# A change to a kernel

A Trainium2 kernel in raw Bass. Each change is traced through the code before it is run; then its result is given, and at the end why.

## The inputs

From the reference program:

~~~python
D_MODEL = 2048
BATCH = 1
SEQ = 256
DEPTH = 1
HEAD_DIM = 128
BRANCH_W = D_MODEL // 2
N_BRANCH = 3
NSA_HEADS = BRANCH_W // HEAD_DIM
NSA_KV_HEADS = NSA_HEADS // 4
NSA_GROUP = NSA_HEADS // NSA_KV_HEADS
CMP_BLOCK = 32
CMP_STRIDE = 16
SEL_BLOCK = 64
SEL_TOPK = 16
WINDOW = 512
Q_BLOCK = 128
SEL_QCHUNK = 16
SB_HEADS = BRANCH_W // HEAD_DIM
HG_DK = 128
HG_DV = 128
HG_HEADS = BRANCH_W // HG_DV
HG_CHUNK = 64
D_FF = 256 * ((8 * D_MODEL // 3 + 255) // 256)
CONV_W = 3
REL_BUCKETS = 32
REL_MAX_DIST = 128
EPS = 1e-6
NEG = -1e30
TINY = 1e-30
NSA_Q = NSA_HEADS * HEAD_DIM
NSA_KV = NSA_KV_HEADS * HEAD_DIM
NSA_GATE = 3 * NSA_HEADS
SB_W = SB_HEADS * HEAD_DIM
HG_KW = HG_HEADS * HG_DK
HG_VW = HG_HEADS * HG_DV
SPLIT_SIZES = (NSA_Q,) + (NSA_KV,) * 6 + (NSA_GATE,) + (SB_W,) * 3 + (HG_KW, HG_KW, HG_VW, HG_VW, N_BRANCH * D_MODEL)
IN_COLS = sum(SPLIT_SIZES)
N_HEADS = 4
BRANCH_WIDTH = N_HEADS * HEAD_DIM
N_BRANCHES = 4
DIFF_DIM = HEAD_DIM // 2
IDX_HEADS = 16
def setup_inputs(seed=0):
    out = dict(first_inputs(seed))
    for name, value in second_inputs(seed + 1).items():
        if name != "x":
            out[name + "_2"] = value
    return out
def setup_inputs(seed=0):
    import zlib
    import numpy as np
    out = dict(_drawn_inputs(seed))
    spreads = {}
    factors = {'norm_attn': 3.96,
     'nsa_q_gain': 8.0,
     'nsa_k_gain': 8.0,
     'cmp_pos': 8.0,
     'rel_bias': 7.347,
     'hg_norm_gain': 8.0,
     'norm_ffn': 4.158,
     'conv_b': 4.206,
     'diff_lq1_2': 64.0,
     'diff_lk1_2': 6.183,
     'diff_lq2_2': 42.048,
     'diff_lk2_2': 31.096,
     'diff_subln_w_2': 42.788,
     'norm_w_2': 3.713,
     'fox_b_f_2': 8.0}
    for name, (base, spread) in spreads.items():
        noise = np.random.default_rng([zlib.crc32(name.encode()), seed]).standard_normal(out[name].shape)
        drawn = base * np.exp(spread * noise) if base else spread * noise
        out[name] = jnp.asarray(drawn.astype(out[name].dtype))
    for name, factor in factors.items():
        out[name] = (out[name] * factor).astype(out[name].dtype)
    return out
~~~

## The kernel

This version passes the check below. Parts that the changes do not touch are left out, as marked.

~~~python
from contextlib import ExitStack
import math
import concourse.bass as bass
import numpy as np
from concourse import mybir
F32 = mybir.dt.float32
F32R = mybir.dt.float32r
I32 = mybir.dt.int32
ALU = mybir.AluOpType
ACT = mybir.ActivationFunctionType
AX = mybir.AxisListType.X
T = 256
P = 128
D = 2048
KT = D // P
# ... lines 16 to 31 left out
RING = 4
# ... lines 33 to 39 left out
BLK = BT * P
# ... lines 41 to 48 left out
N_O = 16
# ... lines 50 to 69 left out
B_O2 = B_Y2 + 4 * N_Y2
N_BLOCKS = B_O2 + N_O
# ... lines 72 to 92 left out
    if isinstance(n, int) and n in (B_V0 - 2, B_V0 - 1):
# ... lines 94 to 117 left out
def build(nc, wstream, xT_d, const_d, vec_d, tab_d, hot_d, out):
# ... lines 119 to 123 left out
    with ExitStack() as ctx:
# ... lines 125 to 135 left out
        def small(name, cols, dt=F32):
# ... lines 137 to 140 left out
        whi = [at(f"whi{i}", [P, BLK], o_hi + i * BLK * 4, F32R) for i in range(RING)]
        wlo = [at(f"wlo{i}", [P, BLK], o_raw + i * BLK * 4, F32R) for i in range(RING)]
        HX = at("HX", [P, 2 * KT, T], o_hh, F32R)
        HH, HL = HX[:, 0:KT, :], HX[:, KT:2 * KT, :]
        XR = at("XR", [P, KT, T], o_hh)
        A = at("arena", [P, 92, T], o_ar)
# ... lines 147 to 149 left out
        XV = [[at(f"XV{i}{j}", [P, 8, P], o_ar + a * TILE, F32R) for j, a in enumerate(two)] for i, two in enumerate(((8, 72), (12, 16)))]
        XT1 = A[:, 8:24, :]
        XT2 = A[:, 0:16, :]
# ... lines 153 to 169 left out
        XG = [XT, A[:, 72:88, :], GL[:, :].rearrange("p (k t) -> p k t", t=T), XT2]
        U_STEP = (16, 32, 36)
        UX = [at(f"UX{i}", [P, KT + d, T], o_ar + a * TILE, F32R) for i, (a, d) in enumerate(zip((40, 24, 8), U_STEP))]
        UH = [u[:, 0:KT, :] for u in UX]
        UL = [u[:, d:d + KT, :] for u, d in zip(UX, U_STEP)]
        NM = [XG[0], XG[1], A[:, 60:76, :], A[:, 40:56, :]]
# ... lines 176 to 182 left out
        btile = [small(f"btile{i}", SEG) for i in range(2)]
        rstd = small("rstd", T)
# ... lines 185 to 198 left out
        gring = [[SCR[:, 3072 + i * T:3072 + (i + 1) * T] for i in range(4)],
                 [A[:, 56, :], A[:, 57, :], gates[:, :], vc[:, :]]]
        assert top[0] <= nc.sbuf_usable_end, (top[0], nc.sbuf_usable_end)
        sqsum, sqt = gates, vc
        def C(c, n=P):
            return cst[:, c:c + n]
# ... lines 205 to 211 stand in the diff
        def early_bank(r, j):
            if r == 0:
                return gps[j % 8][:, :] if j % 8 < 2 else M[:, (1, 2, 3, 4, 0, 5)[j % 8 - 2], :]
            return gps[(use((0, B_UP, B_B)[r]) + j) % 2][:, :] if j % 6 < 2 else M[:, j % 6 - 1, :]
        def y_banks(u):
            return M[:, 2 * (u % 2):2 * (u % 2) + 2, :]
        def down_bank(c):
            return gps[c][:, :] if c < 2 else M[:, c - 2, :]
        def halves(bank):
# ... lines 221 to 227 stand in the diff
 bias_in0 bias_in1
 sb_q sb_z sb_lg sb_lm sb_r sb_a sb_am sb_o sb_out
 hg_ln hg_k hg_kq hg_kl hg_d xv hg_x0 hg_x1 hg_x2 hg_s hg_a hg_c hg_cc
 hg_o hg_ge hg_out
 o_h o_l y_second g_sig y_done y2_out y2_sum mg_h mg_l x_back x_saved
 c_id f_exp f_act f_hi f_lo dn_tile xd_done x2_saved x2_back
 z_sig fox_mm tm_c fs_ln fs_ls fs_lb fs_bias
 ik_copied ix_s ix_r ix_acc lam_p lam_e
 y_f y_h y_l out_done
 att_s att_logit att_max att_exp att_p att_pt att_ptc att_o att_out
 head_sq sum_hi head_ss head_rstd""".split()
# ... lines 239 to 246 left out
        class Step:
            def __init__(self, eng, sem):
                self.eng, self.sem, self.n, self.it, self.per = eng, sem, 0, 0, 0
            def mark(self, ins):
                ins.then_inc(self.sem, 1)
                self.n += 1
                return ins
            def hold(self):
                self.eng.wait_ge(self.sem, self.n + self.it * self.per)
            def link(self, ins):
                self.mark(ins)
                self.hold()
# ... lines 259 to 328 left out
        def gain(r, c):
            o = (V_ATTN, V_FFN, V_N2, V_FIN)[r]
            return vec[:, o + c:o + c + 1] if isinstance(c, int) else vec[:, bass.ds(c + o, 1)]
# ... lines 332 to 340 left out
        def _(sp):
            def load(n, slot):
                g = group_of(n) if isinstance(n, int) else None
                if g is None:
                    sp.dma_start(raw[slot][:, :], pick(wstream, stream_index(n))).then_inc(raw_in[slot], 16)
                    return
                four, to = fourth(n - g), raw[slot][:, :].rearrange("p (c x) -> p c x", c=4)
                if g == B_V0:
                    sp.dma_start(to[:, 0:2, :], wstream[g - 2:g, :, four].rearrange("c p x -> p c x")).then_inc(v0_sem(slot), 16)
# ... lines 350 to 352 left out
                sp.dma_start(to, src).then_inc(raw_in[slot], 16)
            def reload(n, slot, turn, i, j):
                sp.wait_ge(s["gemm_done"], n + 1)
                load(n + RING, slot)
            def reloads(a, b):
                while a < b:
                    n = 4 if group_of(a + RING) else plain_end(a + RING, b + RING) - RING - a
                    n = min(n, b - a)
                    blocks(sp, a, n, reload)
                    a += n
            def spill(layer, first, u0):
                def body(n, slot, turn, i, j):
                    reload(n, slot, turn, i, j)
                    sp.wait_ge(s["evac_done"], i + (u0 + 1))
                    sp.dma_start(pick(gate_d, i + first), gring[layer][j % 4]).then_inc(gate_out[j % 4], 16)
                return body
            def load_x(a, b, sem):
                sp.dma_start(XT[:, a:b, :], xT_d[:, a:b, :]).then_inc(sem, 16)
            def load_piece(n, k):
                sp.dma_start(raw[n][:, fourth(k)], wstream[n][:, fourth(k)]).then_inc(piece_sem(n, k), 16)
            load_x(0, 2, x_in[0])
            sp.dma_start(vec[:, 0:V_QG], vec_d[:, 0:V_QG]).then_inc(s["gains_in"], 16)
# ... lines 375 to 383 left out
            sp.dma_start(raw[3][:, 0:1024], wstream[3][:, 0:1024]).then_inc(half_in, 16)
            sp.dma_start(raw[3][:, 1024:2048], wstream[3][:, 1024:2048]).then_inc(raw_in[3], 16)
            blocks(sp, 0, RING, reload)
            sp.dma_start(vec[:, V_QG:], vec_d[:, V_QG:]).then_inc(s["const_in"], 16)
            sp.dma_start(cst[:, C_ID:], const_d[:, C_ID:]).then_inc(s["const_in"], 16)
            for n in range(RING, 3 * RING):
                reload(n, n % RING, n // RING, 0, 0)
            reloads(3 * RING, B_WOVEN - RING)
            for n in range(B_WOVEN - RING, B_WOVEN + len(WOVEN) + 1):
                reload(n, n % RING, n // RING, 0, 0)
            reloads(B_WOVEN + len(WOVEN) + 1, B_G)
            blocks(sp, B_G, 2 * N_G, spill(0, 0, use(B_G)))
# ... lines 396 to 406 stand in the diff
            pool.dma_start(tab[0:BK, :], tab_d).then_inc(s["tab_in"], 16)
            pool.dma_start(hot[0:BK, :], hot_d).then_inc(s["tab_in"], 16)
            pool.wait_ge(s["bias_evac"], 1)
            pool.dma_start(row_d, brow[0:N_BROW, 0:SEG]).then_inc(s["row_out"], 16)
            pool.wait_ge(s["row_out"], 16)
            for row in range(N_BROW):
                pool.dma_start(bias_d[row:row + 1, :, 0:SEG], row_d[row:row + 1, :].unsqueeze(1).to_broadcast([1, P, SEG])
                               ).then_inc(s["bias_out"], 16)
                pool.wait_ge(s["bias_out"], 16 * (row + 1))
            def bias(row, i):
                flat = bias_d[row].rearrange("a b -> (a b)")
                flat = flat[0:P * ROWW].rearrange("(p c) -> p c", c=ROWW)
                pool.dma_start(btile[i % 2][:, 0:T], flat[:, 127:127 + T]).then_inc(bias_in[i % 2], 16)
                pool.dma_start(btile[i % 2][:, T:SEG], flat[:, 255:255 + P]).then_inc(bias_in[i % 2], 16)
# ... lines 421 to 425 left out
            def beside(n):
                pool.wait_ge(s["gemm_done"], n)
# ... lines 428 to 438 left out
            for k in range(4):
                beside(B_Y + N_Y + k)
                if k == 0:
                    pool.wait_ge(s["evac_done"], use(B_Y + N_Y))
# ... lines 443 to 446 left out
            for k in range(4):
                pool.wait_ge(s["evac_done"], use(B_O + 4 * k + 4))
# ... lines 449 to 457 left out
            for half, done in enumerate((8, 16)):
# ... lines 459 to 462 left out
            for k in range(3 * HEADS2):
# ... lines 464 to 466 left out
                elif k == 1:
                    pool.wait_ge(s["evac_done"], use(B_Z))
# ... lines 469 to 474 left out
            for i in range(-7, 4 * N_Y2 - 2):
# ... lines 476 to 482 left out
                elif n == 4:
                    pool.dma_start(XT2[:, quarter(k), :], x2_d[:, quarter(k), :]).then_inc(s["x2_back"], 16)
            pool.wait_ge(s["x2_back"], 64)
        @block.tensor
        def _(pe):
            def mm3(ps, w, mh, ml, slot, first, last, **kw):
                pe.matmul(ps, whi[slot][:, w], mh, start=first, stop=False, **kw)
                pe.matmul(ps, whi[slot][:, w], ml, start=False, stop=False, **kw)
                return pe.matmul(ps, wlo[slot][:, w], mh, start=False, stop=last, **kw)
# ... lines 492 to 501 left out
            def cols(t):
                return slice(t * P, (t + 1) * P)
# ... lines 504 to 518 left out
            def project(n0, count, mh, ml, fresh=None):
                u0 = use(n0)
                def body(n, slot, turn, i, j):
                    pe.wait_ge(s["lo_ready"], n + 1)
                    u, bank = u0 + i, (u0 + j) % 2
                    if not (isinstance(u, int) and u < 2):
                        pe.wait_ge(s["evac_done"], u - 1)
                    for q in range(4 if fresh else 1):
                        ks = range(4 * q, 4 * q + 4) if fresh else range(KT)
                        if fresh:
                            pe.wait_ge(fresh[0], fresh[1] + q + 1)
                        ins = group(gps[bank][:, :], ks, KT, cols, mh, ml, slot)
                    ins.then_inc(s["gemm_done"], 1)
                blocks(pe, n0, count, body)
            def values(n, fresh=None):
# ... lines 534 to 537 left out
                pe.wait_ge(s["lo_ready"], n + 1)
                if fresh:
                    pe.wait_ge(fresh[0], fresh[1] + b + 1)
                for t in range(2):
                    if b == 0:
                        pe.wait_ge(s["evac_done"], u + t - 1)
                    bank = gps[(u + t) % 2][:, :].rearrange("p (c f) -> p c f", c=4)
# ... lines 545 to 556 left out
                ins.then_inc(s["gemm_done"], 1)
            def branch(n0, x):
                u0 = use(n0)
                def body(n, slot, turn, i, j):
                    pe.wait_ge(s["lo_ready"], n + 1)
                    pe.wait_ge(s["evac_done"], u0 + i - 1)
# ... lines 563 to 565 left out
                    ins.then_inc(s["gemm_done"], 1)
                blocks(pe, n0, N_Y, body)
            def pair(n0, sem, marks, mh, mx, between=None, free=None):
                u0, k0 = use(n0), 0
                pe.wait_ge(s["evac_done"], free or u0 - 1)
                for count, k1 in marks:
                    pe.wait_ge(sem, count)
                    for b in range(2):
                        if k0 == 0:
                            pe.wait_ge(s["lo_ready"], n0 + b + 1)
                            pe.wait_ge(s["evac_done"], free or u0 + b - 1)
                        ins = group(gps[(u0 + b) % 2][:, :], range(k0, k1), KT, cols, mh, mx, (n0 + b) % RING)
                        if k1 == KT:
                            ins.then_inc(s["gemm_done"], 1)
# ... lines 580 to 582 left out
            def hk(k):
                return HH[:, k, :]
            def xk(k):
# ... lines 586 to 599 left out
            def norm_sums(r):
                bank = sums[r]
                if r != 0:
                    pe.wait_ge(s["acc_ready"], r)
# ... lines 604 to 608 left out
                ins.then_inc(s["ss_ready"], 1)
            def early(r, n0, began, count):
                for j in range(began, began + count):
                    n = n0 + j
                    pe.wait_ge(s["lo_ready"], n + 1)
                    if r == 0 and j == 6:
                        pe.wait_ge(s["bias_evac"], 1)
                    if r == 0 and j == 7:
                        pe.wait_ge(s["ln_ready"], 1)
                    if j > (7 if r == 0 else 5):
                        pe.wait_ge(s["evac_done"], use(n0) + j - (7 if r == 0 else 5))
                    ins = group(early_bank(r, j), range(KT), KT, cols, lambda k: UH[r][:, k, :], lambda k: ux(r, k), n % RING)
                    ins.then_inc(s["gemm_done"], 1)
# ... lines 622 to 626 left out
            pe.wait_ge(s["warm_zero"], 1)
            for i in range(N_WARM):
                pe.matmul(M[:, 5, 0:T], A[:, 20, 0:P], A[:, 20, :], start=True, stop=True)
            def piece(n, q):
# ... lines 631 to 633 left out
                for k in range(4 * q, 4 * q + 4) if n == 0 else ():
                    pe.wait_ge(*x_done("xg_l", "x_low", k))
                    ins = mm2(early_bank(0, n), cols(k), UH[0][:, k, :], ux(0, k), n, k == 0, k == KT - 1)
                if q == 3:
                    ins.then_inc(s["gemm_done"], 1)
# ... lines 639 to 646 left out
            ins.then_inc(s["gemm_done"], 1)
# ... lines 648 to 770 left out
            pe.wait_ge(s["evac_done"], use(B_G))
# ... lines 772 to 829 left out
            def down_block(n, slot, turn_, i, j):
                pe.wait_ge(s["lo_ready"], n + 1)
# ... lines 832 to 835 left out
                ins.then_inc(s["gemm_done"], 1)
            for half in range(2):
                n0 = B_DN + half * (N_DN // 2)
                pe.wait_ge(s["lo_ready"], n0 + 1)
                for c in (2, 3, 4, 5, 6, 7, 0, 1) if half == 0 else range(8):
                    if half == 1:
                        pe.wait_ge(s["xd_done"], c + 1)
                    elif c == 0:
                        pe.wait_ge(s["evac_done"], use(B_DN))
# ... lines 845 to 849 left out
                ins.then_inc(s["gemm_done"], 1)
                blocks(pe, n0 + 1, N_DN // 2 - 3, down_block)
                n1 = n0 + N_DN // 2 - 2
                pe.wait_ge(s["lo_ready"], n1 + 1)
                for b, c in ((0, 0), (0, 1), (0, 2), (0, 3), (1, 0), (0, 4), (1, 1), (0, 5), (1, 2), (0, 6), (1, 3), (0, 7),
                             (1, 4), (1, 5), (1, 6), (1, 7)):
                    if b and c == 0:
                        pe.wait_ge(s["lo_ready"], n1 + 2)
# ... lines 858 to 861 left out
                    if b == 0 and c == 7:
                        ins.then_inc(s["gemm_done"], 1)
                    if b and c < 7:
                        ins.then_inc(s["dn_tile"], 1)
                ins.then_inc(s["gemm_done"], 1)
# ... lines 867 to 876 left out
            pe.wait_ge(s["evac_done"], use(B_Z))
# ... lines 878 to 883 left out
            pe.matmul(M[:, 5, 0:2], ones, lam[:, 0:2], start=True, stop=True).then_inc(s["fox_mm"], 1)
# ... lines 885 to 952 left out
            for i in range(4 * N_Y2):
# ... lines 954 to 956 left out
                pe.wait_ge(s["lo_ready"], n + 1)
                if i >= 2:
                    pe.wait_ge(s["y2_out"], i - 1)
                for c in range(4):
                    for k in range(4):
                        kk = 4 * (i // N_Y2) + k
                        ins = mm3(M[:, 2 * (i % 2) + c // 2, (c % 2) * T:(c % 2 + 1) * T], cols(c * 4 + k),
# ... lines 964 to 983 stand in the diff
            f = act.activation
            def split(n, slot, turn):
                if isinstance(n, int) and group_of(n) == B_V0:
                    act.wait_ge(v0_sem(slot), 32)
                act.wait_ge(raw_in[slot], (turn + 1) * 16)
                f(whi[slot][:, :], raw[slot][:, :], ACT.Copy).then_inc(s["hi_ready"], 1)
            def ahead(n, slot, turn):
                s2 = slot + AHEAD
                if isinstance(n, int) and n + AHEAD >= N_BLOCKS:
                    return
                split(n + AHEAD, s2 % RING, turn + s2 // RING)
            def plain(n0, count, take=None):
# ... lines 996 to 999 left out
                blocks(act, n0, count if n0 + count < N_BLOCKS else count - AHEAD, body)
                if n0 + count >= N_BLOCKS:
                    for j in range(count - AHEAD, count):
                        body(n0 + j, (n0 + j) % RING, (n0 + j) // RING, j, j)
            def to_scratch(began):
                def take(n, bank, i, j, it):
                    c = i + began
                    act.wait_ge(s["evac_done"], c + (use(B_G0) + 1))
                    d = SCR[:, c * T:(c + 1) * T] if isinstance(i, int) else SCR[:, bass.ds(c * T, T)]
# ... lines 1009 to 1012 left out
            def advance(count):
                while count:
                    first, end, take = [x for x in stages if x[0] <= at[0] < x[1]][0]
                    n = min(count, end - at[0])
                    plain(at[0], n, take(at[0] - first))
                    at[0] += n
                    count -= n
            def root(r):
                act.preload_act_table_set("sqrt_and_others")
                act.wait_ge(s["ss_ready"], r + 1)
                f(rstd[:, :], sums[r], ACT.Sqrt, bias=cst[:, C_EPS:C_EPS + 1], scale=1.0 / D).then_inc(s["ln_ready"], 1)
            def high(r, k):
                act.wait_ge(s["hp_ready"], 4 * r + k + 1)
                c = slice(4 * k, 4 * k + 4)
                f(HH[:, c, :], NM[r][:, c, :], ACT.Copy).then_inc(s["hh_ready"], 1)
# ... lines 1028 to 1030 left out
            def early(r, n0):
# ... lines 1032 to 1040 left out
                act.wait_ge(s["evac_done"], use(n0 + EARLY[r]))
            act.preload_act_table_set("sqrt_and_others")
            def high_piece(n, q):
                act.wait_ge(piece_sem(n, q), 16)
                f(whi[n][:, fourth(q)], raw[n][:, fourth(q)], ACT.Copy).then_inc(piece_done("hi", n, q)[0], 1)
            def x_high(i):
                f(UH[0][:, i, :], XT[:, i, :], ACT.Identity, scale=gain(0, i)).then_inc(x_done("xg_h", "x_high", i)[0], 1)
# ... lines 1048 to 1062 left out
            for h in range(2):
                act.wait_ge(raw_in[3] if h else half_in, 16)
                c = slice(1024 * h, 1024 * h + 1024)
                f(whi[3][:, c], raw[3][:, c], ACT.Copy).then_inc(half_done("hi", h)[0], 1)
# ... lines 1067 to 1083 left out
            act.wait_ge(s["evac_done"], use(B_SB))
# ... lines 1085 to 1116 left out
            def reversed_tokens(half):
                k = slice(8 * half, 8 * half + 8)
                f(XV[half][0][:, :, :], HH[:, k, T - 1:P - 1:-1], ACT.Copy)
                f(XV[half][1][:, :, :], HL[:, k, T - 1:P - 1:-1], ACT.Copy).then_inc(s["xv"], 1)
# ... lines 1121 to 1164 left out
            act.wait_ge(s["evac_done"], use(B_G))
# ... lines 1166 to 1211 left out
            def operand(n):
                if n == 1:
                    act.wait_ge(s["o_l"], 1)
                if n == 2:
                    act.wait_ge(s["gemm_done"], B_Y + N_Y)
# ... lines 1217 to 1222 left out
            def merged_high(sem, done, mg, i, w):
                act.wait_ge(sem, done)
                f(HH[:, w * i:w * i + w, :], A[:, mg + w * i:mg + w * i + w, :], ACT.Copy).then_inc(s["mg_h"], 1)
# ... lines 1226 to 1352 left out
            for i in range(4 * HEADS2):
# ... lines 1354 to 1362 left out
                if i in (HEADS2 - 1, HEADS2):
                    act.wait_ge(s["evac_done"], use(B_G2))
# ... lines 1365 to 1397 left out
            for h in range(2):
                act.wait_ge(s["ss_ready"], 4 + h)
                f(rstd[:, token_half(h)], M[:, 4 + h, 0:P], ACT.Sqrt, bias=cst[:, C_EPS:C_EPS + 1], scale=1.0 / D
                  ).then_inc(s["ln_ready"], 1)
        @block.vector
        def _(dve):
            me = Step(dve, s["dve_step"])
            tt, ts, stt = dve.tensor_tensor, dve.tensor_scalar, dve.scalar_tensor_tensor
            def split(n, slot, turn):
                dve.wait_ge(s["hi_ready"], n + 1)
                if isinstance(n, int) and n == N_NSA - 1:
                    w = whi[slot][:, :].rearrange("p (k c) -> p k c", c=P)
                    r = raw[slot][:, :].rearrange("p (k c) -> p k c", c=P)
                    tt(w[:, :, 32:56], r[:, :, 0:24], w[:, :, 0:24].bitcast(F32), ALU.subtract).then_inc(s["lo_ready"], 1)
                    return
                tt(wlo[slot][:, :], raw[slot][:, :], whi[slot][:, :].bitcast(F32), ALU.subtract).then_inc(s["lo_ready"], 1)
# ... lines 1414 to 1432 left out
            def to_arena(dst0):
                def take(n, u0, i, j):
                    dve.wait_ge(s["gemm_done"], n + 1)
                    join(tile(i + dst0), gps[(u0 + j) % 2][:, :]).then_inc(s["evac_done"], 1)
                return take
            def woven(n, u0, i, j):
                k = n - B_WOVEN
                if WOVEN[k]:
                    dve.wait_ge(s["gemm_done"], n + 1)
                    join(tile(20 + N_SB1 - 1 + sum(WOVEN[:k])), gps[use(n) % 2][:, :]).then_inc(s["evac_done"], 1)
            def values(group, began):
                def take(n, u0, i, j):
# ... lines 1445 to 1447 left out
                    for t in range(2):
                        if t == 0:
                            dve.wait_ge(s["v_half"], group + 1)
                        else:
                            dve.wait_ge(s["gemm_done"], n + 1)
                        bank, w = gps[(u + t) % 2], slice(t * P, t * P + P)
# ... lines 1454 to 1458 left out
                        dve.tensor_copy(d, src).then_inc(s["evac_done"], 1)
                return take
            def to_gates(n, u0, i, j):
                dve.wait_ge(s["gemm_done"], n + 1)
                join(gates[0:56, :], gps[(u0 + j) % 2][0:56, :]).then_inc(s["evac_done"], 1)
            def to_ring(layer, began):
                def take(n, u0, i, j):
                    dve.wait_ge(s["gemm_done"], n + 1)
# ... lines 1467 to 1472 left out
                    join(gring[layer][r], gps[(u0 + j) % 2][:, :]).then_inc(s["evac_done"], 1)
                return take
            def to_scratch(began):
                def take(n, u0, i, j):
                    dve.wait_ge(s["gemm_done"], n + 1)
# ... lines 1478 to 1481 left out
                    join(d, gps[(u0 + j) % 2][:, :]).then_inc(s["evac_done"], 1)
# ... lines 1483 to 1495 left out
            def advance(count):
                while count:
                    first, end, take = [x for x in stages if x[0] <= at[0] < x[1]][0]
                    n = min(count, end - at[0])
                    plain(at[0], n, use(at[0]), take(at[0] - first))
                    at[0] += n
                    count -= n
            def factor(r):
                dve.wait_ge(s["ln_ready"], r + 1)
                dve.reciprocal(rstd[:, :], rstd[:, :]).then_inc(s["rstd_ready"], 1)
                dve.wait_ge(s["rstd_ready"], r + 1)
            def fold(d, a, done):
                tt(d[:, 0:a, :], d[:, 0:a, :], d[:, a:2 * a, :], ALU.add).then_inc(s["sq_sum"], 1)
                if a > 1:
                    dve.wait_ge(s["sq_sum"], done)
            def normed(r, k, sem):
                c = slice(4 * k, 4 * k + 4)
                if r == 0:
                    for i in range(4 * k, 4 * k + 4):
                        ins = stt(NM[0][:, i, :], XT[:, i, :], gain(0, i), rstd[:, :], ALU.mult, ALU.mult)
                    ins.then_inc(sem, 1)
                    return
                tt(NM[r][:, c, :], XG[r][:, c, :], rstd[:, :].unsqueeze(1).to_broadcast([P, 4, T]), ALU.mult).then_inc(sem, 1)
            def low(r, k):
                dve.wait_ge(s["hh_ready"], 4 * r + k + 1)
                c = slice(4 * k, 4 * k + 4)
                tt(HL[:, c, :], NM[r][:, c, :], HH[:, c, :].bitcast(F32), ALU.subtract).then_inc(s["h_ready"], 1)
# ... lines 1523 to 1525 left out
            def pick_tiles(view, c):
                return view[:, c, :] if isinstance(c, slice) else pick_tile(view, c)
            def early(r, n0, take):
                if r:
                    ahead(n0, n0 % RING, n0 // RING)
                if r == 2:
                    dve.wait_ge(s["sq_ready"], 6)
                    for i, a in enumerate((4, 2, 1)):
# ... lines 1534 to 1536 left out
                for j in range(EARLY[r]):
                    dve.wait_ge(s["gemm_done"], n0 + j + 1)
                    d = A[:, early_tile(j) if r == 0 else j, :] if take is None else btile[j % 2][:, 0:T]
                    me.link(join(d, early_bank(r, j)))
                    tt(d, d, rstd[:, :], ALU.mult).then_inc(s["evac_done"], 1)
# ... lines 1542 to 1547 left out
                    if take:
                        take(j)
                    if j in LOW_AT[r]:
                        low(r, LOW_AT[r].index(j))
                    if j in NORM_AT[r]:
                        normed(r, NORM_AT[r].index(j), s["hp_ready"])
            def square_up(r, x, i):
# ... lines 1555 to 1561 stand in the diff
                    ins.then_inc(s["xg_ready"], 1)
            def no_squares():
                dve.memset(sqt[:, :], 0.0)
                me.mark(dve.memset(sqsum[:, :], 0.0))
            def summed(r):
                me.hold()
                tt(sqsum[:, :], sqsum[:, :], sqt[:, :], ALU.add).then_inc(s["acc_ready"], 1)
# ... lines 1569 to 1573 left out
            dve.memset(A[:, 20, :], 0.0).then_inc(s["warm_zero"], 1)
            dve.memset(ones, 1.0)
            dve.memset(cst[:, C_EPS:C_EPS + 1], EPS).then_inc(s["ones_in"], 1)
            dve.wait_ge(s["gains_in"], 16)
            def low_piece(n, q):
                dve.wait_ge(*piece_done("hi", n, q))
                c = fourth(q)
                tt(wlo[n][:, c], raw[n][:, c], whi[n][:, c].bitcast(F32), ALU.subtract).then_inc(piece_done("lo", n, q)[0], 1)
            def x_low(i):
                dve.wait_ge(*x_done("xg_h", "x_high", i))
                stt(UL[0][:, i, :], XT[:, i, :], gain(0, i), UH[0][:, i, :].bitcast(F32), ALU.mult, ALU.subtract
                    ).then_inc(x_done("xg_l", "x_low", i)[0], 1)
            for q in range(4):
                x_low(4 * q)
                x_low(4 * q + 1)
                low_piece(0, q)
                x_low(4 * q + 2)
                x_low(4 * q + 3)
# ... lines 1592 to 1596 left out
            for h in range(2):
                dve.wait_ge(*half_done("hi", h))
                c = slice(1024 * h, 1024 * h + 1024)
                tt(wlo[3][:, c], raw[3][:, c], whi[3][:, c].bitcast(F32), ALU.subtract).then_inc(half_done("lo", h)[0], 1)
            def add_squares(k):
# ... lines 1602 to 1604 left out
                tt(SQ[0][:, 0:4, :], SQ[0][:, 0:4, :], SQ[0][:, 4 * k:4 * k + 4, :], ALU.add).then_inc(s["sq_sum"], 1)
# ... lines 1606 to 1655 left out
            dve.wait_ge(s["gemm_done"], B_WOVEN + len(WOVEN))
# ... lines 1657 to 1684 left out
            def nsa_logits(h):
# ... lines 1686 to 1692 left out
                stt(sc[:, 16:23], M[:, 0, T + 16:T + 23], SCALE, bt[:, T + 31:SEG:16], ALU.mult, ALU.add).then_inc(s["att_logit"], 1)
# ... lines 1694 to 1699 left out
                ts(st[:, 0:6], st[:, 16:22], -1.0, None, ALU.mult).then_inc(s["att_max"], 1)
# ... lines 1701 to 1713 left out
            dve.wait_ge(s["evac_done"], use(B_HG))
            ts(tiles(20, 28), tiles(20, 28), SCALE, None, ALU.mult).then_inc(s["sb_q"], 1)
# ... lines 1716 to 1726 left out
            for h in range(HEADS):
# ... lines 1728 to 1732 left out
                if h in (4, 6):
                    t = h // 2 - 2
                    dve.wait_ge(s["gemm_done"], B_HG + 24)
# ... lines 1736 to 1753 left out
            for lv in range(8):
# ... lines 1755 to 1761 left out
                if lv == 7:
                    mask = C(C_GT).bitcast(I32).unsqueeze(1).to_broadcast([P, HEADS, P])
                    me.link(dve.copy_predicated(by_head(AA1), mask, by_head(AA0)))
                    tt(by_head(AA0), by_head(AA0), C(C_LE).unsqueeze(1).to_broadcast([P, HEADS, P]), ALU.mult).then_inc(s["hg_a"], 1)
# ... lines 1766 to 1773 left out
                else:
                    tt(ks(m), ks(m), firsts(HK, m), ALU.mult)
                    tt(qs(m), qs(m), seconds(HQ, m), ALU.mult).then_inc(s["hg_x2"], 1)
                    me.link(tt(seconds(HF, m), seconds(HF, m), seams(m), ALU.add))
# ... lines 1778 to 1781 left out
                if lv == 0:
                    dve.wait_ge(s["hg_d"], 1)
                    for aa, b in ((AA0, 2), (AA1, 4)):
                        ins = tt(by_head(aa), by_head(M[:, b:b + 2, :].rearrange("p a b -> p (a b)")),
                                 ident.unsqueeze(1).to_broadcast([P, HEADS, P]), ALU.mult)
# ... lines 1787 to 1799 left out
            def lookup(t, i, n):
                return t[:, bass.ds(i * T, n)] if not isinstance(i, int) else t[:, i * T:i * T + n]
            def branch(first, mg, tmp, gate, began=0, sigs=0):
                def take(n, u0, i, j):
# ... lines 1804 to 1807 left out
                    both = tt(y2, y2, banks[:, :, 0:T], ALU.add)
                    if first:
                        me.link(both)
                        tt(d, y, g, ALU.mult).then_inc(s["evac_done"], 1)
                    else:
                        both.then_inc(s["evac_done"], 1)
                        dve.wait_ge(s["evac_done"], u0 + i + 1)
                        dve.wait_ge(s["g_sig"], sigs + (began + i) // 2 + 1)
                        me.link(tt(y, y, g, ALU.mult))
                        tt(d, d, y, ALU.add).then_inc(s["y_done"], 1)
                return take
            def merged_low(done, mg, i, w):
                dve.wait_ge(s["mg_h"], done)
                tt(HL[:, w * i:w * i + w, :], A[:, mg + w * i:mg + w * i + w, :],
# ... lines 1822 to 1828 stand in the diff
                    bank = gps[(u0 + j) % 2]
                    me.link(tt(d, d, bank[:, T:2 * T], ALU.add))
                    tt(d, d, bank[:, 0:T], ALU.add).then_inc(s["evac_done"], 1)
                    dve.wait_ge(s["evac_done"], u0 + i + 1)
                    square_up(r, d, i)
                return take
# ... lines 1835 to 1843 left out
            dve.wait_ge(s["evac_done"], use(B_Y + N_Y))
# ... lines 1845 to 1865 left out
            blocks(dve, B_O, N_O - RING, take_split, me, 3)
            for i in range(N_O - RING, N_O - 1):
                n = B_O + i
                take_split(n, n % RING, n // RING, i, i)
            take(B_UP - 1, use(B_O), N_O - 1, N_O - 1)
            early_low(1, 4 + KT, N_O - 1)
            plain(B_UP - 1, 1)
            dve.wait_ge(s["x_saved"], 64)
            def taps(u, i, j, pair):
                product = btile[j % 2][:, 0:T]
                v0 = V_CONV + 4 * i
                col = (lambda k: vec[:, bass.ds(v0 + k, 1)]) if not isinstance(i, int) else (lambda k: vec[:, v0 + k:v0 + k + 1])
                c = cbuf[:, (j // 2) % 2, j % 2, :]
                dve.wait_ge(s["c_id"], i + 1)
                me.link(stt(c[:, 1:T], product[:, 0:T - 1], col(1), c[:, 1:T], ALU.mult, ALU.add))
                stt(c[:, 2:T], product[:, 0:T - 2], col(0), c[:, 2:T], ALU.mult, ALU.add).then_inc(s["f_taps"], 1)
# ... lines 1882 to 1898 left out
            with dve.Fori(EARLY[1] // 4, N_UP // 4) as it:
                me.it, me.per, me.n = it, 6, began - EARLY[1] // 4 * 6
                for j in range(4):
                    dve.wait_ge(s["gemm_done"], it * 4 + (B_UP + j + 1))
                    join(btile[j % 2][:, 0:T], gps[(u0 + j) % 2][:, :]).then_inc(s["evac_done"], 1)
                    ahead(it * 4 + (B_UP + j), (B_UP + j) % RING, it + (B_UP + j) // RING)
                    dve.wait_ge(s["evac_done"], it * 4 + (u + j + 1))
# ... lines 1906 to 1909 left out
            def down_tile(half, c):
                if c < 7:
                    dve.wait_ge(s["dn_tile"], 7 * half + c + 1)
                else:
                    dve.wait_ge(s["gemm_done"], B_DN + (half + 1) * (N_DN // 2))
                d, bank = XR[:, 8 * half + c, :], down_bank(c)
                me.link(tt(d, d, bank[:, T:2 * T], ALU.add))
                tt(d, d, bank[:, 0:T], ALU.add).then_inc(s["xd_done"], 1)
# ... lines 1918 to 1956 left out
            tt(lsf[:, 0:8].rearrange("p (t h) -> p t h", t=2), tmv[:, :, 16:20],
               vec[:, V_BF:V_BF + 4].unsqueeze(1).to_broadcast([P, 2, 4]), ALU.add).then_inc(s["fs_ln"], 1)
# ... lines 1959 to 1977 left out
            for h in range(HEADS2):
                o = M[:, h // 2, (h % 2) * T:(h % 2) * T + T]
                fb = foxb(h)
                stt(fb[:, 0:T], o, lsf[:, 36 + h:37 + h], mask[:, 0:T], ALU.add, ALU.add).then_inc(s["fs_bias"], 1)
                stt(fb[:, T:SEG], o[:, 0:P], lsf[:, 32 + h:33 + h], mask[:, T:SEG], ALU.add, ALU.add).then_inc(s["fs_bias"], 1)
            advance(1)
            acc = SCR[:, 768:768 + SEG]
            for h in range(IDX_HEADS):
# ... lines 1986 to 1993 left out
                stt(acc[:, T:SEG], r[:, T:SEG], w0, prev[:, T:SEG], ALU.mult, ALU.add).then_inc(s["ix_acc"], 1)
# ... lines 1995 to 2011 left out
            def logits(i):
# ... lines 2013 to 2030 left out
                ts(st[:, 0:2 * n], st[:, 16:16 + 2 * n], -1.0, None, ALU.mult).then_inc(s["att_max"], 1)
# ... lines 2032 to 2043 left out
            for i in range(4 * HEADS2):
# ... lines 2045 to 2047 left out
                if kind == 2:
                    me.link(ts(st[:, 18:20], st[:, 18:20], lam[:, 9:10], None, ALU.mult))
                for t, w in enumerate((slice(0, T), slice(T, SEG))):
                    ins = ts(E[:, w], E[:, w], st[:, 16 + t:17 + t], None, ALU.mult)
                if kind == 2:
                    me.link(ins)
                    for t, (a, b) in enumerate(((0, T), (T, SEG))):
                        ins = stt(E[:, a:b], E[:, SEG + a:SEG + b], st[:, 18 + t:19 + t], E[:, a:b], ALU.mult, ALU.add)
# ... lines 2056 to 2073 left out
                if i in (3 * HEADS2 + 1, 3 * HEADS2 + 2):
                    b = i - 3 * HEADS2 - 1
                    dve.wait_ge(s["head_rstd"], 4)
                    me.mark(dve.reciprocal(SCR[:, b * 512:b * 512 + 512], SCR[:, b * 512:b * 512 + 512]))
            me.hold()
            me.link(stt(tiles(24, 28), tiles(24, 28), vec[:, V_SUB:V_SUB + 1], SCR[:, 0:1024], ALU.mult, ALU.mult))
            me.link(ts(tiles(24, 28), tiles(24, 28), 1.0 - lambda_init, None, ALU.mult))
# ... lines 2081 to 2087 left out
            def gated(i):
                n, c = i // N_Y2, slice((i % N_Y2) * 1024, (i % N_Y2 + 1) * 1024)
                dve.wait_ge(s["g_sig"], 8 + i + 1)
                dve.wait_ge(s["gemm_done"], B_Y2 + i + 1)
# ... lines 2092 to 2094 left out
                if n:
                    dve.wait_ge(s["y2_out"], i + 1)
                    tt(MG2[:, c], MG2[:, c], tmp2[i % 2], ALU.add).then_inc(s["y2_sum"], 1)
# ... lines 2098 to 2100 left out
            for i in range(3 * N_Y2, 4 * N_Y2):
                gated(i)
                if i > 3 * N_Y2:
                    merged_low(N_Y + i - 3 * N_Y2, 16, i - 3 * N_Y2 - 1, 4)
                if i == 4 * N_Y2 - 1:
                    merged_low(N_Y + N_Y2, 16, N_Y2 - 1, 4)
# ... lines 2107 to 2131 stand in the diff
    return np.where(n < exact, n, np.minimum(big, 31))
def _constants():
    c = np.zeros((P, N_CONST), np.float32)
    i = np.arange(P)
    r, q = i[:, None], i[None, :]
    c[:, C_ID:C_ID + P] = r == q
# ... lines 2138 to 2161 left out
def kernel(**inputs):
# ... lines 2163 to 2165 left out
    stream = np.zeros((N_BLOCKS, P, BLK), np.float32)
# ... lines 2167 to 2200 left out
    def cols(at, v):
        v = v.reshape(-1, P).T
        vec[:, at:at + v.shape[1]] = v
# ... lines 2204 to 2224 left out
    ins = {"wstream": stream, "xT": np.ascontiguousarray(a["x"][0].reshape(T, KT, P).transpose(2, 1, 0)),
           "consts": const, "vecs": vec, "tables": tab, "onehot": hot}
# ... lines 2227 to 2232 left out
~~~

## The check

Each version is built for the chip and then run in the instruction-level simulator with its race detector on. The run must end, and the outputs must be finite and agree with the reference within bounds. A version can fail by a data race, a semaphore race, a deadlock, NaN or inf, wrong values, a read of memory that it has not written, or a refusal by the build. The simulator fills memory that was never written with NaN and refuses most reads of bytes that still belong to an earlier tile.

## Change 1, to the kernel above

~~~diff
--- before.py
+++ after.py
@@ -205,7 +205,8 @@
         ones, ident = ones_r[:, :].bitcast(F32), C(C_ID)
         gps = [ctx.enter_context(nc.psum_tensor(f"gemm{i}", [P, 512], F32)) for i in range(2)]
         M = ctx.enter_context(nc.psum_tensor("mix", [P, 6, 512], F32))
-        OUT_AT = (0, 1, 2, 4, 8, 12, KT)
+        OUT_AT = ((0, 4, 8, 12, KT), (0, 1, 2, 4, 8, 12, KT))
+        LAST = 2
         def token_half(h):
             return slice(h * P, h * P + P)
         sums = [M[:, b, 0:T] for b in (5, 5, 0, 5)]
@@ -221,7 +222,7 @@
             return bank.rearrange("p (c t) -> p t c", c=2)
         names = """gains_in ones_in const_in tab_in bias_rows bias_evac row_out bias_out
  sq_ready sq_sum acc_ready xg_ready xg_h xg_l f_taps hp_ready rstd_ready ss_ready ln_ready fin_out hh_ready h_ready
- fin_sq warm_zero hi_ready lo_ready hi_piece lo_piece x_high x_low gemm_done evac_done
+ fin_tile fin_sq warm_zero hi_ready lo_ready hi_piece lo_piece x_high x_low gemm_done evac_done
  act_step dve_step g0_sig
  nsa_qk blk_f blk_h blk_l gelu_act gelu_dve
  cmp_ready cmp_mm v_half gexp gate_ready
@@ -396,11 +397,12 @@
             reloads(B_G0, B_G2)
             blocks(sp, B_G2, 4 * N_G, spill(1, 2 * N_G, use(B_G2)))
             blocks(sp, B_Y2, N_BLOCKS - RING - B_Y2, reload)
-            for k, (a, b) in enumerate(zip(OUT_AT, OUT_AT[1:])):
+            pieces = [(h, a, b) for h in range(2) for a, b in zip(OUT_AT[h], OUT_AT[h][1:])]
+            for k, (h, a, b) in enumerate(pieces):
                 sp.wait_ge(s["fin_out"], k + 1)
-                sp.dma_start(out[P * a:P * b, :].rearrange("(k p) t -> p k t", p=P), NM[3][:, a:b, :]
+                sp.dma_start(out[P * a:P * b, token_half(h)].rearrange("(k p) t -> p k t", p=P), NM[3][:, a:b, token_half(h)]
                              ).then_inc(s["out_done"], 16)
-            sp.wait_ge(s["out_done"], (len(OUT_AT) - 1) * 16)
+            sp.wait_ge(s["out_done"], len(pieces) * 16)
         @block.gpsimd
         def _(pool):
             pool.wait_ge(piece_in[1][2], 16)
@@ -964,20 +966,30 @@
                                   YH[:, kk, :], YL[:, kk, :], n % RING, k == 0, k == 3)
                 ins.then_inc(s["gemm_done"], 1)
             pair(B_O2, s["mg_l"], [(N_Y + i + 1, 4 * i + 4) for i in range(N_Y2)], hk, xk)
-            project(B_O2 + 2, N_O - 3, hk, xk)
-            def sum_half(h, squares, first):
-                return pe.matmul(M[:, 4 + h, 0:P], ones, squares[:, token_half(h)], start=first, stop=not first)
-            n = N_BLOCKS - 1
-            pe.wait_ge(s["lo_ready"], n + 1)
-            for k in range(KT):
-                ins = mm3(M[:, 0, 0:T], cols(k), HH[:, k, :], HL[:, k, :], n % RING, k == 0, k == KT - 1)
-            ins.then_inc(s["gemm_done"], 1)
-            pe.wait_ge(s["acc_ready"], 3)
+            project(B_O2 + 2, N_O - 2 - LAST, hk, xk)
+            def half_tile(n, h):
+                slot, bank = n % RING, M[:, 2 * h + n % 2, 0:T]
+                for k in range(KT):
+                    pe.matmul(bank.rearrange("p (c t) -> p c t", c=2), whi[slot][:, cols(k)], HX[:, k::KT, token_half(h)],
+                              start=k == 0, stop=False)
+                    ins = pe.matmul(bank[:, 0:P], wlo[slot][:, cols(k)], HH[:, k, token_half(h)], start=False, stop=k == KT - 1)
+                ins.then_inc(s["fin_tile"], 1)
+            def sum_half(h):
+                if h == 0:
+                    pe.wait_ge(s["acc_ready"], 3)
+                pe.wait_ge(s["fin_sq"], h + 1)
+                pe.matmul(M[:, 4 + h, 0:P], ones, sqsum[:, token_half(h)], start=True, stop=False)
+                pe.matmul(M[:, 4 + h, 0:P], ones, sqt[:, token_half(h)], start=False, stop=False)
+                pe.matmul(M[:, 4 + h, 0:P], ones, btile[0][:, token_half(h)], start=False, stop=True).then_inc(s["ss_ready"], 1)
             for h in range(2):
-                sum_half(h, sqsum, True)
-            for h in range(2):
-                pe.wait_ge(s["fin_sq"], h + 1)
-                sum_half(h, sqt, False).then_inc(s["ss_ready"], 1)
+                for b in range(LAST):
+                    n = N_BLOCKS - LAST + b
+                    if h == 0:
+                        pe.wait_ge(s["lo_ready"], n + 1)
+                    half_tile(n, h)
+                    if h == 1 and b == 0:
+                        sum_half(0)
+            sum_half(1)
         @block.scalar
         def _(act):
             me = Step(act, s["act_step"])
@@ -1555,7 +1567,7 @@
                 me.hold()
                 me.link(tt(sqsum[:, :], sqsum[:, :], sqt[:, :], ALU.add))
                 me.mark(tt(sqt[:, :], x, x, ALU.mult))
-                if isinstance(i, int) and i == (KT - 2 if r == 3 else KT - 1):
+                if isinstance(i, int) and i == (KT - LAST - 1 if r == 3 else KT - 1):
                     summed(r)
                 ins = ts(pick_tile(XG[r], i), x, gain(r, i), None, ALU.mult)
                 if r == 1 or r == 2 and i % 4 == 3:
@@ -1822,7 +1834,7 @@
                    HH[:, w * i:w * i + w, :].bitcast(F32), ALU.subtract).then_inc(s["mg_l"], 1)
             def residual(r, x):
                 def take(n, u0, i, j):
-                    if r == 3 and isinstance(i, int) and i == KT - 1:
+                    if r == 3 and isinstance(i, int) and i >= KT - LAST:
                         return
                     dve.wait_ge(s["gemm_done"], n + 1)
                     d = x[:, i, :] if isinstance(i, int) else x[:, bass.ds(i, 1), :].rearrange("p o t -> p (o t)")
@@ -2107,25 +2119,31 @@
                 plain(B_Y2 + i, 1)
             dve.wait_ge(s["x2_back"], 64)
             plain(B_O2, N_O, use(B_O2), residual(3, XT2), 3)
-            d = XT2[:, KT - 1, :]
-            dve.wait_ge(s["gemm_done"], N_BLOCKS)
+            def add_half(h, b):
+                w, bank = token_half(h), M[:, 2 * h + (N_BLOCKS - LAST + b) % 2, 0:T]
+                d = XT2[:, KT - LAST + b, w]
+                dve.wait_ge(s["fin_tile"], LAST * h + b + 1)
+                me.link(tt(d, d, bank[:, P:T], ALU.add))
+                me.link(tt(d, d, bank[:, 0:P], ALU.add))
+                return tt((sqt[:, w], btile[0][:, w])[b], d, d, ALU.mult)
+            def scale_half(h):
+                w = token_half(h)
+                for b in range(LAST):
+                    d = XT2[:, KT - LAST + b, w]
+                    ins = ts(d, d, gain(3, KT - LAST + b), None, ALU.mult)
+                me.mark(ins)
+                dve.wait_ge(s["ln_ready"], 4 + h)
+                dve.reciprocal(rstd[:, w], rstd[:, w]).then_inc(s["rstd_ready"], 1)
+                dve.wait_ge(s["rstd_ready"], 4 + h)
+                me.hold()
+                for a, b in zip(OUT_AT[h], OUT_AT[h][1:]):
+                    tt(NM[3][:, a:b, w], XT2[:, a:b, w], rstd[:, w].unsqueeze(1).to_broadcast([P, b - a, P]), ALU.mult
+                       ).then_inc(s["fin_out"], 1)
             dve.wait_ge(s["acc_ready"], 3)
             for h in range(2):
-                w = token_half(h)
-                me.link(tt(d[:, w], d[:, w], M[:, 0, w], ALU.add))
-                tt(sqt[:, w], d[:, w], d[:, w], ALU.mult).then_inc(s["fin_sq"], 1)
-            for h in range(2):
-                w = token_half(h)
-                me.mark(ts(d[:, w], d[:, w], gain(3, KT - 1), None, ALU.mult))
-            for h in range(2):
-                w = token_half(h)
-                dve.wait_ge(s["ln_ready"], 4 + h)
-                dve.reciprocal(rstd[:, w], rstd[:, w]).then_inc(s["rstd_ready"], 1)
-            dve.wait_ge(s["rstd_ready"], 5)
-            me.hold()
-            for a, b in zip(OUT_AT, OUT_AT[1:]):
-                tt(NM[3][:, a:b, :], XT2[:, a:b, :], rstd[:, :].unsqueeze(1).to_broadcast([P, b - a, T]), ALU.mult
-                   ).then_inc(s["fin_out"], 1)
+                add_half(h, 0)
+                add_half(h, 1).then_inc(s["fin_sq"], 1)
+                scale_half(h)
 def _bucket(dist, exact, far):
     n = np.maximum(dist, 0)
     big = exact + (np.log(np.maximum(n, 1).astype(np.float32) / exact) / math.log(far / exact) * (32 - exact)).astype(np.int32)
~~~

### Trace

1. The diff, hunk by hunk.
   - `OUT_AT` becomes two tuples, one per token half, and `LAST = 2` is new.
   - One semaphore name, `fin_tile`, is added.
   - SP now stores 4 + 6 pieces of `NM[3]`, each limited to one token half, and waits `out_done` for all of them.
   - PE: `project` covers 12 blocks instead of 13. The last two blocks run per half into `M` banks 0 to 3. The squares are summed in banks 4 and 5 from `sqsum`, `sqt` and `btile[0]`.
   - `square_up` closes `sqsum` at tile 13 instead of 14.
   - `residual` skips tiles 14 and 15.
   - The DVE tail becomes `add_half` and `scale_half`, on `XT2`, `sqt`, `btile[0]`, `rstd` and `NM[3]`.

2. Block coverage on PE. `pair` does blocks 0 and 1 of `B_O2`. `project(B_O2 + 2, N_O - 2 - LAST, ...)` does 2 to 13, and `n = N_BLOCKS - LAST + b` gives 14 and 15. Each runs once per half. `gemm_done` now ends at `N_BLOCKS - 2`. SP's last `reload` uses n = N_BLOCKS - 5 and waits for N_BLOCKS - 4, so it is met. DVE `take` would wait for N_BLOCKS - 1 and N_BLOCKS, but `i >= KT - LAST` returns first. The old `dve.wait_ge(s["gemm_done"], N_BLOCKS)` is removed. No printed wait needs the missing two counts.

3. Does `i` arrive as an int at 13 and 14? The guard needs `isinstance(i, int)`. The DVE `plain` and `blocks` bodies are left out. The old code already needed ints at 14 (`KT - 2`) and 15. The new need is 13. Loops shown step by four, as in `it * 4`, and ACT peels the last `AHEAD` blocks. Twelve looped trips plus a remainder would make 12 to 15 plain ints. The printed lines do not settle it, but nothing printed contradicts it.

4. Weights of the last two blocks. PE waits `lo_ready` n + 1 for each block at h = 0, and the slots are two consecutive residues mod 4. Could a slot be overwritten before h = 1 uses it? The final reloads load up to block N_BLOCKS - 1, and no load follows, so `whi` and `wlo` stay put.

5. The matmul arithmetic. `HX` is [P, 32, 256]. `HX[:, k::KT, token_half(h)]` picks rows k and k + 16 (for k = 15: 15 and 31), so the moving operand is [P, 2, 128]. The output `"p (c t) -> p c t"` of a 256-column bank is [P, 2, 128]. Columns 0:128 get whi·HH and 128:256 get whi·HL. Then wlo·HH adds into `bank[:, 0:P]`. The first matmul at k = 0 has `start` and covers all 256 columns. The later ones add, because the Trainium skill's PSUM page says a matmul without `first_mm` accumulates where the bit is set. Only one group is ever open in each bank. The operands are F32R throughout, as in `mm3`.

6. Bank use. For h = 0 the banks are 0 and 1 in parity order, and for h = 1 they are 2 and 3. `add_half` uses the same formula, `2 * h + (N_BLOCKS - LAST + b) % 2`. Is an earlier reader still in these banks? The y2 stage used banks 0 to 3, and DVE read them in `gated`. The last `merged_low(N_Y + N_Y2, ...)` is after the last `gated` on DVE, and PE's `pair` waits `mg_l` to N_Y + N_Y2. This closes banks 0 to 3. While DVE reads bank 0 or 1, PE writes another bank, so there is no collision. ACT reads `M[:, 4 + h, 0:P]` after `ss_ready` 4 + h, while PE is at most in banks 2, 3 or 5.

7. `fin_tile`. The issue order is (0,0), (0,1), (1,0), sum 0, (1,1), sum 1. DVE waits `LAST * h + b + 1`, that is 1, 2, 3, 4. The same order produces the counts, and PE is the only producer. The increment sits on the last matmul, and the TensorE page states that matmuls complete in program order, so the count means the whole bank is ready.

8. The sum of squares. At i = 13, `square_up` adds tile 12 into `sqsum`, writes tile 13's square into `sqt`, and `summed` holds and adds it, raising `acc_ready` to 3. DVE waits `acc_ready` 3 before `add_half` rewrites `sqt`. Tile 14's square goes to `sqt` and tile 15's to `btile[0]`. PE adds all three with `ones`: 14 + 1 + 1 = 16 tiles. In `add_half` the square is taken after both linked adds and before the gain, as for the other tiles.

9. Does `fin_sq` cover the `sqt` write too? Only `add_half(h, 1)` carries the increment. Between the two squares DVE passes two `me.link` waits on later DVE instructions. VectorE is a strict FIFO, and its page says the next operation starts after the pipe empties unless it is not held. The square of b = 0 is followed by two linked operations that finish before the square of b = 1 is issued, so it has landed.

10. `btile[0]` as a new home. It is F32 by the default of `small`, with SEG columns, and 0:256 is used. Its printed users are the bias DMAs, `early` and `taps`, all of earlier phases whose products were waited for many stages ago. `foxb` is left out, but its use precedes the attention output that feeds `B_O2`. DVE writes each half before `fin_sq`, and PE reads after it.

11. Does the new order of the DVE tail hang? `add_half(0, ...)` needs `fin_tile` 2. `scale_half(0)` then waits `ln_ready` 4, which needs ACT, which needs `ss_ready` 4 from `sum_half(0)`. That follows `half_tile` (1,0) on PE, which waits for nothing from DVE, and `fin_sq` 1 is already signalled. PE then finishes (1,1) and blocks on `fin_sq` 2. DVE leaves `scale_half(0)`, runs `add_half(1, ...)` and signals it. No cycle forms. ACT's tail waits `ss_ready` 4 and 5 in this same order.

12. Counts of `rstd`. Earlier norms raised `ln_ready` and `rstd_ready` to 3. `ln_ready` 4 + h and `rstd_ready` 4 + h therefore match. ACT writes `rstd` half 1 only after `fin_sq` 2, which DVE raises after its reads of half 0, and the columns are disjoint. `me.hold()` after the marked gain multiply covers tile 15. Tile 14's multiply is older in the same queue, and the reciprocal with its wait lies between it and its reader.

13. The output. `fin_out` rises 10 times in the order in which `pieces` is built: h = 0 over (0,4,8,12,16), then h = 1 over (0,1,2,4,8,12,16). SP waits k + 1 for k = 0 to 9 and then `out_done` 160, which only a full set of DMAs can reach. The DRAM slice `out[P * a:P * b, token_half(h)]` has 512-byte runs and the same [P, b - a, 128] shape as the source. A half-0 store may be in flight while DVE writes half 1 of the same tiles. The rows interleave, but no byte is shared.

14. The extra semaphore counts against the 256 on the core, of which some are reserved, and the total cannot be formed because the other allocations are left out. DVE operands: each `tt` has one PSUM input at most.

15. Weighing. No certain fault was found. The riskiest new access is PE's read of `sqt` and `btile[0]` per half, closed by `pe.wait_ge(s["fin_sq"], h + 1)`. The next is the store of half 0 beside the write of half 1, closed by disjoint columns. What remains is the unseen peeling in `blocks` and the semaphore total. The forecast is that the version passes.

Verdict before the run: it passes the check (chance of passing: 87 in 100).

### Result

The version passed the check.

## Why change 1 passed

A near version failed with a data race:

~~~text
PsumBankConflict: PSUM bank conflict (core 0): PE WRITE(mix) and the earlier DVE READ(mix) both use PSUM bank 2, partitions 0-31, and nothing orders them: the earlier instruction is DVE instruction #2078 and engine PE is only synchronized with DVE instructions through #2070.
Prior Instruction I-18896 : DVE TensorTensor wait:S[dve_step]>=452 out=[dt.float32@arena_63_set+3584:[[23552, 128], [1, 128]]] in=[dt.float32@arena_63_set+3584:[[23552, 128], [1, 128]], dt.float32@mix_set:[[3072, 128], [1, 128]]] op=AluOpType.add  update:S[dve_step]++1
[cut]
~~~

From that version to this one:

~~~diff
--- before.py
+++ after.py
@@ -969,5 +969,5 @@
             project(B_O2 + 2, N_O - 2 - LAST, hk, xk)
             def half_tile(n, h):
-                slot, bank = n % RING, M[:, n % 2, h * T:h * T + T]
+                slot, bank = n % RING, M[:, 2 * h + n % 2, 0:T]
                 for k in range(KT):
                     pe.matmul(bank.rearrange("p (c t) -> p c t", c=2), whi[slot][:, cols(k)], HX[:, k::KT, token_half(h)],
@@ -2121,5 +2121,5 @@
             plain(B_O2, N_O, use(B_O2), residual(3, XT2), 3)
             def add_half(h, b):
-                w, bank = token_half(h), M[:, (N_BLOCKS - LAST + b) % 2, h * T:h * T + T]
+                w, bank = token_half(h), M[:, 2 * h + (N_BLOCKS - LAST + b) % 2, 0:T]
                 d = XT2[:, KT - LAST + b, w]
                 dve.wait_ge(s["fin_tile"], LAST * h + b + 1)
~~~

The break is in PSUM. PE starts the first `half_tile(n, 1)` after half 0 with only `lo_ready` waits at `h == 0`, so nothing from DVE holds it back while `add_half(0, 0)` still reads the first half. The second one follows `sum_half(0)`, which waits for `fin_sq` 1.

The passing lines give each half its own banks: `bank = M[:, 2 * h + n % 2, 0:T]`, repeated in `add_half`. Half 0 uses mix banks 0 and 1, half 1 uses 2 and 3, and the sums use `M[:, 4 + h, 0:P]`.

The near version had `M[:, n % 2, h * T:h * T + T]`: disjoint columns of the same bank. Its message names a DVE add into `arena_63_set+3584`, which is 14 × 256, hence tile 14 of `XT2`, half 0, reading mix offset 0. This is the second add of `add_half(0, 0)`. The PE writer's instruction is not named; it is likely `half_tile` for the same `n` with h = 1. PE was synchronized through DVE #2070, but the reader is #2078. PSUM bank 2 is likely mix bank 0, as the two `gps` tensors are allocated first.

The deciding rule is on the PSUM page: two engines on one bank and quadrant collide even at disjoint columns. The message likewise names only the bank and partitions 0-31, not columns, as what the two share.

The trace in hindsight. The forecast was right. Step 6 decided it: with halves in banks 0, 1 and 2, 3, "PE writes another bank". Step 15 ranked the `sqt` and `btile[0]` reads as riskiest, while the near run shows the bank choice to be the tight spot.

One step is false. Step 10: "Its printed users are the bias DMAs, `early` and `taps`" omits `join(btile[j % 2][:, 0:T], gps[(u0 + j) % 2][:, :])` in the `dve.Fori` loop, also an earlier phase.

Step 3 guessed at the peeling in `blocks`, step 6 relied on left-out reads in `gated`, and step 10 on the unseen `foxb`. For the simulator, the pass settles the peeling, the semaphore total left open in step 14, and those earlier uses. Step 9's order between the two squares on a chip is not run.

To carry over. When a tail is split so that PE fills a second half while DVE still reads the first, check that the halves use different PSUM banks or that PE waits for the reads; disjoint columns of one bank are not enough.
